# A change to a kernel

A Trainium2 kernel in raw Bass. Each change is traced through the code before it is run; then its result is given, and at the end why.

## The inputs

From the reference program:

~~~python
D_MODEL = 1024
BATCH = 1
SEQ = 256
DEPTH = 1
DEC_BATCH = 8
DEC_SEQ = 1
PAST_LEN = 2048
PAGE_SIZE = 128
D_CONV = D_MODEL
CONV_W = 3
D_SSM = D_MODEL
SSM_H = 16
SSM_GROUPS = D_SSM // SSM_H
STATE_N = 64
DT_MIN = 0.001
DT_MAX = 0.1
N_EXPERTS = 64
TOP_K = 8
N_ROUTE_GROUPS = 8
TOPK_GROUPS = 4
D_EXPERT = 256
D_SHARED = 256
ROUTED_SCALE = 2.5
LN_EPS = 1e-5
ALPHA = (2.0 * DEPTH) ** 0.25
BETA = (8.0 * DEPTH) ** -0.25
D_IN = 3 * D_CONV + D_SSM + 2 * D_MODEL
kernel_name = "hybrid_shortconv_s5_moe_decode_step"
F32 = jnp.float32
~~~

The reference program's inputs, by name, type and shape:

~~~text
x_prompt: float32 [1, 256, 1024]
x_sample: float32 [8, 1, 1024]
state_conv: float32 [1, 8, 2, 1024]
state_ssm_re: float32 [1, 8, 64, 64]
state_ssm_im: float32 [1, 8, 64, 64]
w_in: float32 [1, 1024, 6144]
b_in: float32 [1, 6144]
conv_w: float32 [1, 3, 1024]
w_conv_out: float32 [1, 1024, 1024]
a_re: float32 [1, 64, 64]
a_im: float32 [1, 64, 64]
log_dt: float32 [1, 64]
ssm_b_re: float32 [1, 64, 64, 16]
ssm_b_im: float32 [1, 64, 64, 16]
ssm_c_re: float32 [1, 64, 16, 64]
ssm_c_im: float32 [1, 64, 16, 64]
ssm_d: float32 [1, 1024]
w_glu: float32 [1, 1024, 1024]
b_glu: float32 [1, 1024]
w_ssm_out: float32 [1, 1024, 1024]
w_o: float32 [1, 1024, 1024]
ln1_g: float32 [1, 1024]
ln1_b: float32 [1, 1024]
w_router: float32 [1, 1024, 64]
router_bias: float32 [1, 64]
w_gate: float32 [1, 64, 1024, 256]
w_up: float32 [1, 64, 1024, 256]
w_down: float32 [1, 64, 256, 1024]
ws_gate: float32 [1, 1024, 256]
ws_up: float32 [1, 1024, 256]
ws_down: float32 [1, 256, 1024]
ln2_g: float32 [1, 1024]
ln2_b: float32 [1, 1024]
~~~

## The kernel

This version passes the check below. Parts that the changes do not touch are left out, as marked.

~~~python
from contextlib import ExitStack
import numpy as np
import concourse.bass as bass
from concourse import mybir
ALU = mybir.AluOpType
ACT = mybir.ActivationFunctionType
AX = mybir.AxisListType
F32 = mybir.dt.float32
I32 = mybir.dt.int32
P = 128
D = 1024
KC = D // P
LP = 256
NS = 8
T = LP + NS
G, H, N = 64, 16, 64
NT = G * N // P
PB = P // 32
SEG = 64
NSEG = LP // SEG
SS = NS // NSEG
ROW = SEG + SS
HC = KC // 2
E = 64
F = 256
FC = F // P
TOPK, RG, TOPG = 8, 8, 4
EG = E // RG
ROUTED_SCALE = 2.5
EPS = 1e-5
ALPHA = 2.0 ** 0.25
TC = 3
US, CG, XC, BG, GA, GB, CONV, GLU, SSM, OUT = (i * KC for i in range(10))
STRIPS = 10 * KC
RING = 4
UNIT = 2
UNITS = NT // UNIT
TURN_AT = 5
Y_AFTER = [CONV - 11 + 2 * c for c in range(KC)]
V_BIN = 0
V_BGLU = V_BIN + 6 * KC
V_CW = V_BGLU + KC
V_D = V_CW + 3 * KC
V_LN = V_D + KC
V_ARE = V_LN + 4 * KC
V_AIM = V_ARE + NT
V_LDT = V_AIM + NT
V_RB = V_LDT + NT
NV = V_RB + E
EXP_C = [1.0 / 5040, 1.0 / 720, 1.0 / 120, 1.0 / 24, 1.0 / 6, 0.5, 1.0, 1.0]
LN2_HI, LN2_LO = 0.693359375, -2.12194440e-4
PI2_A, PI2_B, PI2_C = 6.28125, 1.9350051879882812e-03, 3.0199159819567e-07
MAGIC = 12582912.0
GONE = -1e30
class Steps:
    def __init__(self, eng, sem):
        self.eng, self.sem, self.n = eng, sem, 0
    def did(self, ins):
        ins.then_inc(self.sem, 1)
        self.n += 1
        return self.n
    def settle(self):
        self.eng.wait_ge(self.sem, self.n)
def build(nc, x_t, w_front, vecs, b_sm, c_sm, h0, conv_state, w_router, w_gu, w_dn,
          o_y, o_conv_p, o_conv_s, o_ssm_p, o_ssm_s):
    with ExitStack() as ctx:
        def sb(name, shape, dt=F32):
            return ctx.enter_context(nc.sbuf_tensor(name, shape, dt))
        def sem(name):
            return ctx.enter_context(nc.semaphore(name))
        def carve(flat, *shapes):
            at, out = 0, []
            for shape in shapes:
                n = int(np.prod(shape))
                names = "abcd"[:len(shape)]
                v = flat[:, at:at + n].rearrange(f"p ({' '.join(names)}) -> p {' '.join(names)}", **{m: k for m, k in zip(names, shape)})
                out.append(v)
                at += n
            assert at <= flat.shape[1], (at, flat.shape)
            return out
        SL = 64
        SLOTS = 4
        PAIRS = E // 2
        BIG = float(1 << 20)
        GU_BANK = 0
        SUM_BANKS = (1, 4, 5)
        MEAN_BANK, SQUARE_BANK = (4, 7), (7, 0)
        SHARED_BANKS = (7, 4, 2, 3)
# ... lines 89 to 92 left out
        mu = sb("mu", [P, 3, T])
        sml = sb("sml", [P, 24, NT])
        cst = sb("cst", [P, KC, 2, NS])
        rounds = sb("rounds", [P, 1], I32)
        idx = sb("idx", [P, 2], mybir.dt.uint32)
        xT = sb("xT", [P, KC, T])
        us = sb("us", [P, KC, T])
        cgb = sb("cgb", [P, KC, T])
        xcb = sb("xcb", [P, KC, T])
        bgb = sb("bgb", [P, KC, T])
        ring = sb("ring", [P, RING, KC, P])
        low = sb("low", [P, 6 * D])
        high = sb("high", [P, 2 * NT * T + 4096 + 2 * NT * SEG + NT * ROW + 2 * NT * 32 + 2 * NT * NS])
        b_in_sm, bb, bT = carve(low[:], (2, NT, 32), (2, NT, 32), (2, KC, P))
        gab, gbb = carve(low[:], (KC, T), (KC, T))
        xt, prod, cosT, sinT, decay, cS, h0s = carve(
            high[:], (2, NSEG, NT, ROW), (2, 4, UNIT * LP), (NT, SEG), (NT, SEG), (NT, ROW), (2, NT, 32), (2, NT, NS))
        x_rows, xg, y_rows = carve(low[:], (2, D), (2, KC, P), (2, D))
        gu, dn, xrow, wr = carve(high[:], (SLOTS, KC, 2 * F), (SLOTS, FC, D), (TC, D), (KC, E))
        hT, sil, hT_sl, h_sl, sil_sl, scores, rt, top8, cmp, before, scores_t, logits_t = carve(
            ring[:].rearrange("p s k m -> p (s k m)"), (FC, T), (FC, T), (FC, 2 * SL), (F,), (F,),
            (TC, E), (5, TC, E), (TC, RG, 8), (TC, RG, RG), (RG, RG), (TC * P,), (T,))
        val, pos, S, iota, pk, small, group = carve(xT[:].rearrange("p k t -> p (k t)"), (TC, E, 2), (TC, E), (2, TC, 2 * SL), (SL,), (TC, E), (64,), (3, TC, RG))
        token_no, sw = carve(us[:].rearrange("p k t -> p (k t)"), (T,), (2, T))
        wr_g = y_rows[:, 1, 0:KC * E].rearrange("p (k e) -> p k e", k=KC)
        meta, dest = carve(sml[:].rearrange("p a t -> p (a t)"), (2, 2), (2, 1))
        r_, x1, sq = xcb[:], cgb[:], us[:]
        acc = xcb[:]
        tok = [P, P, NS]
        x_dram = nc.dram_tensor("x_rows_dram", [T, D], F32, kind="Internal").ap()
        tokid = small[:, 0:TC]
        router_bias = sml[0:E, 23, 0:1]
        psum = ctx.enter_context(nc.psum_tensor("banks", [P, 8, 512], F32))
        Y_BANK = (4, 7)
        s_vec, s_x, s_b, s_c, s_h0, s_cst = (sem(n) for n in ("vec_loaded", "x_loaded", "b_loaded", "c_loaded", "h0_loaded", "cst_loaded"))
        slot_loaded = [sem(f"slot{i}_loaded") for i in range(RING)]
        strips_done = sem("strips_done")
        bank_free = [sem(f"bank{i}_free") for i in range(2)]
        ident_ready = sem("ident_ready")
        before_ready = sem("before_ready")
# ... lines 133 to 137 left out
        bb_ready = sem("bb_ready")
        bt_turned = sem("bt_turned")
        bt_ready = sem("bt_ready")
        negc_ready = sem("negc_ready")
        bx_ready = sem("bx_ready")
        bx_used = sem("bx_used")
        demod_done = sem("demod_done")
        xt_made = sem("xt_made")
        rot_done = sem("rot_done")
        h_made = sem("h_made")
        fin_ready = sem("final_states_ready")
        y_ready_ssm = sem("ssm_out_ready")
        y_used = sem("ssm_out_used")
        z_ready = sem("z_ready")
        v_ready = sem("v_ready")
        u_ready = sem("u_ready")
        glu_ready = sem("glu_ready")
        m_ready = sem("m_ready")
        conv_stored = sem("conv_stored")
# ... lines 157 to 207 left out
        added = sem("added")
        y_ready = sem("y_ready")
        stored = sem("stored")
        def over_segments(table, k):
            return table[:, UNIT * k:UNIT * k + UNIT].rearrange("p (o t) s -> p o t s", o=1).broadcast_to([P, NSEG, UNIT, SEG])
        def by_segments(ap):
            return ap.rearrange("p t (g s) -> p g t s", s=SEG)
        def half_prod(k, i):
            return prod[:, k % 2, i].rearrange("p (g t s) -> p g t s", t=UNIT, s=SEG)
        def prompt_part(r, k):
            return xt[:, r, :, UNIT * k:UNIT * k + UNIT, 0:SEG]
        def samples(ap):
            return ap.rearrange("p t (g i) -> p g t i", i=SS)
        with nc.Block() as block:
            def n_rounds(eng):
                eng.wait_ge(lists_ready, 1)
                return eng.value_load(rounds[0:1, 0:1], min_val=1, max_val=5)
            @block.sync
            def _(sp):
                sp.dma_start(vec[:], vecs).then_inc(s_vec, 16)
                sp.dma_start(xT[:], x_t).then_inc(s_x, 16)
                sp.dma_start(ring[:, 0], w_front[0]).then_inc(slot_loaded[0], 16)
                sp.dma_start(b_in_sm, b_sm).then_inc(s_b, 16)
                for n in range(1, RING):
                    sp.dma_start(ring[:, n], w_front[n]).then_inc(slot_loaded[n], 16)
                sp.dma_start(h0s, h0).then_inc(s_h0, 16)
                sp.dma_start(cst[:], conv_state).then_inc(s_cst, 16)
                sp.dma_start(cS, c_sm).then_inc(s_c, 16)
                parts = [("gu", E, 3), ("dn", E, 3), ("gu", 0, 0), ("gu", 1, 1), ("dn", 0, 0), ("dn", 1, 1), ("gu", 2, 2), ("dn", 2, 2)]
                for n in range(RING, STRIPS):
                    sp.wait_ge(strips_done, n - RING + 1)
                    sp.dma_start(ring[:, n % RING], w_front[n]).then_inc(slot_loaded[n % RING], 16)
                    if n == GA + 4:
                        sp.wait_ge(u_ready, 1)
                        sp.dma_start(o_conv_p, cgb[:, :, LP - 2:LP]).then_inc(conv_stored, 16)
                        sp.dma_start(o_conv_s[:, :, 0], cst[:, :, 1]).then_inc(conv_stored, 16)
                        sp.dma_start(o_conv_s[:, :, 1], cgb[:, :, LP:T]).then_inc(conv_stored, 16)
                    if n == GLU + 2:
                        sp.wait_ge(fin_ready, 3)
                        sp.dma_start(o_ssm_p, sml[:, 18:20]).then_inc(ssm_stored, 16)
                        sp.dma_start(o_ssm_s, h0s).then_inc(ssm_stored, 16)
                        sp.wait_ge(y_ready_ssm, KC)
                        sp.dma_start(wr, w_router).then_inc(router_loaded, 16)
                    if n > GLU + 2 and n % 2 == 0 and parts:
                        kind, e, s = parts.pop(0)
                        if kind == "gu":
                            sp.dma_start(gu[:, s], w_gu[e]).then_inc(gu_in[s], 16)
                        else:
                            sp.dma_start(dn[:, s], w_dn[e]).then_inc(dn_in[s], 16)
                for c in range(TC):
# ... lines 258 to 263 left out
                R = n_rounds(sp)
# ... lines 265 to 284 left out
            def _(pool):
                st = Steps(pool, pool_own)
                st.did(pool.memset(ones[:], 1.0))
                st.settle()
                pool.affine_select(out=ident[:], in_=ones[:], pattern=[[-1, P]], compare_op=ALU.is_equal,
                                   fill=0.0, base=0, channel_multiplier=1).then_inc(ident_ready, 1)
                pool.affine_select(out=tri[:], in_=ones[:], pattern=[[1, P]], compare_op=ALU.is_gt,
                                   fill=0.0, base=0, channel_multiplier=-1).then_inc(before_ready, 1)
                pool.wait_ge(s_c, 16)
                pool.tensor_scalar(cS[:, 1], cS[:, 1], -1.0, None, ALU.mult).then_inc(negc_ready, 1)
                for k in range(UNITS):
                    pool.wait_ge(demod_done, k + 1)
                    pool.tensor_tensor(prompt_part(0, k), half_prod(k, 0), half_prod(k, 1), ALU.add)
                    pool.tensor_tensor(prompt_part(1, k), half_prod(k, 2), half_prod(k, 3), ALU.subtract).then_inc(xt_made, 1)
                for k in range(UNITS):
                    pool.wait_ge(rot_done, k + 1)
                    pool.tensor_tensor(prompt_part(0, k), half_prod(k, 0), half_prod(k, 1), ALU.subtract)
                    pool.tensor_tensor(prompt_part(1, k), half_prod(k, 2), half_prod(k, 3), ALU.add).then_inc(h_made, 1)
                pool.wait_ge(h_made, UNITS)
                for r in range(2):
                    pool.tensor_copy(samples(h0s[:, r]), xt[:, r, :, :, SEG:ROW]).then_inc(fin_ready, 1)
                pool.tensor_copy(sml[:, 18:20], xt[:, :, NSEG - 1, :, SEG - 1]).then_inc(fin_ready, 1)
                pool.wait_ge(router_loaded, 16)
                pool.wait_ge(y_ready_ssm, KC)
                for k in range(KC):
                    pool.tensor_scalar(wr_g[:, k], wr[:, k], vec[:, V_LN + k:V_LN + k + 1], None, ALU.mult).then_inc(gained, 1)
                pool.wait_ge(strips_done, STRIPS)
                pool.affine_select(out=before, in_=ones[:, 0:RG * RG].rearrange("p (g h) -> p g h", g=RG), pattern=[[1, RG], [-1, RG]],
                                   compare_op=ALU.is_gt, fill=0.0, base=0, channel_multiplier=0).then_inc(before_ready, 1)
                pool.memset(x_rows, 0.0).then_inc(gathers_cleared, 1)
                for b in range(2):
                    pool.wait_ge(bank_free[b], STRIPS // 2)
                pool.iota(iota, pattern=[[1, SL]], base=0, channel_multiplier=0, allow_small_or_imprecise_dtypes=True).then_inc(iotas_ready, 1)
                pool.iota(tokid, pattern=[[P, TC]], base=1, channel_multiplier=1, allow_small_or_imprecise_dtypes=True).then_inc(iotas_ready, 1)
# ... lines 319 to 323 left out
                def gather(u):
                    pool.sem_inc(rows_moved, 1)
                    pool.indirect_dma_start(x_rows[:, u], None, x_dram, bass.IndirectOffsetOnAxis(ap=idx[:, u:u + 1], axis=0),
                                            bounds_check=last_x, oob_is_err=False).then_inc(gathered[u], 16)
                for u in range(2):
                    pool.wait_ge(idx_ready, u + 1)
                    gather(u)
                R = n_rounds(pool)
# ... lines 332 to 338 left out
            def _(act):
                act.sem_inc(y_copied, 1)
                act.wait_ge(angles_ready, 1)
                act.activation(sml[:, 8:10], sml[:, 8:10], ACT.Sin).then_inc(sines_ready, 1)
                act.wait_ge(s_vec, 16)
                def projected(n, out, func):
                    act.wait_ge(strips_done, n + 1)
                    act.activation(out[:, n % KC], psum[:, 5 + n % 2, 0:T], func,
                                   bias=vec[:, V_BIN + n:V_BIN + n + 1]).then_inc(bank_free[n % 2], 1)
                for n in range(US, TURN_AT):
                    projected(n, us, ACT.Identity)
                act.wait_ge(bt_turned, 1)
                for r in range(2):
                    act.activation(bT[:, r].rearrange("p (a c) s -> p a (c s)", a=2), psum[:, 2 * r:2 * r + 2, :], ACT.Copy).then_inc(bt_ready, 1)
                for n in range(TURN_AT, CG):
                    projected(n, us, ACT.Identity)
                for n in range(CG, XC):
                    projected(n, cgb, ACT.Identity)
                for n in range(XC, BG):
                    projected(n, xcb, ACT.Identity)
                for n in range(BG, GA):
                    projected(n, bgb, ACT.Identity)
                for n in range(GA, GB):
                    projected(n, gab, ACT.Sigmoid)
                for n in range(GB, CONV):
                    projected(n, gbb, ACT.Sigmoid)
                act.wait_ge(y_used, KC)
                act.activation(us[:], us[:], ACT.Gelu_apprx_tanh).then_inc(z_ready, 1)
                for n in range(GLU, SSM):
                    act.wait_ge(strips_done, n + 1)
                    act.activation(xcb[:, n % KC], psum[:, 5 + n % 2, 0:T], ACT.Sigmoid,
                                   bias=vec[:, V_BGLU + n % KC:V_BGLU + n % KC + 1]).then_inc(bank_free[n % 2], 1)
                def squares(nth, src):
                    for n in range(KC):
                        act.wait_ge(centered, nth * KC + n + 1)
                        act.activation(sq[:, n], src[:, n], ACT.Square).then_inc(squared, 1)
                    act.wait_ge(var_ready, nth + 1)
                    act.activation(mu[:, 1], mu[:, 1], ACT.Sqrt).then_inc(std_ready, 1)
# ... lines 377 to 392 left out
                R = n_rounds(act)
                def rows_in(u, it):
                    act.wait_ge(turned, it)
                    act.activation(xg[:, u].rearrange("p (b k) s -> p b (k s)", b=2), psum[:, 2:4], ACT.Copy).then_inc(xg_ready, 1)
# ... lines 397 to 414 left out
            def _(dve):
                dve.sem_inc(hx_ready, 1)
                st = Steps(dve, dve_own)
                def do(ins):
                    st.did(ins)
                    st.settle()
                V = vec
                a_re, a_im, ldt = (V[:, c:c + NT] for c in (V_ARE, V_AIM, V_LDT))
                S_ = [sml[:, i] for i in range(24)]
                dt_, ard, aid, mag, lr, li, fr, fi = S_[0:8]
                sin_, cos_, t0, t1, t2, t3 = S_[8:14]
                def exp(out, x):
                    do(dve.tensor_scalar(t0, x, 1.4426950408889634, MAGIC, ALU.mult, ALU.add))
                    do(dve.tensor_scalar(t0, t0, -MAGIC, None, ALU.add))
                    do(dve.tensor_scalar(t0, t0, -126.0, 127.0, ALU.max, ALU.min))
                    do(dve.scalar_tensor_tensor(t1, t0, -LN2_HI, x, ALU.mult, ALU.add))
                    do(dve.scalar_tensor_tensor(t1, t0, -LN2_LO, t1, ALU.mult, ALU.add))
                    do(dve.tensor_scalar(t2, t1, EXP_C[0], None, ALU.mult))
                    for c in EXP_C[1:-1]:
                        do(dve.scalar_tensor_tensor(t2, t2, c, t1, ALU.add, ALU.mult))
                    do(dve.tensor_scalar(t3.bitcast(I32), t0, 127.0, 8388608.0, ALU.add, ALU.mult))
                    do(dve.scalar_tensor_tensor(out, t2, EXP_C[-1], t3, ALU.add, ALU.mult))
# ... lines 437 to 467 left out
                def wide(v, m):
                    return v.rearrange("p (t o) -> p t o", o=1).broadcast_to([P, NT, m])
# ... lines 470 to 483 left out
                while m < SEG:
# ... lines 485 to 496 left out
                    do(dve.tensor_tensor(t2, vc, vs, ALU.mult))
                    st.did(dve.tensor_tensor(wc, t0, t1, ALU.subtract))
                    do(dve.tensor_scalar(ws, t2, 2.0, None, ALU.mult))
                    vc, vs, wc, ws = wc, ws, (S_[16] if wc is S_[14] else S_[14]), (S_[17] if ws is S_[15] else S_[15])
                    m *= 2
                carry_re, carry_im = S_[20], S_[21]
                st.did(dve.tensor_tensor(carry_re, mag, vc, ALU.mult))
                st.did(dve.tensor_tensor(carry_im, mag, vs, ALU.mult))
# ... lines 505 to 509 left out
                do(dve.tensor_tensor(q[3], h0s[:, 0], wide(li, NS), ALU.mult))
                st.did(dve.tensor_tensor(xt[:, 0, :, :, SEG:ROW], samples(q[0]), samples(q[1]), ALU.subtract))
                do(dve.tensor_tensor(xt[:, 1, :, :, SEG:ROW], samples(q[2]), samples(q[3]), ALU.add))
                def turned_back(k):
                    at = slice(UNIT * k, UNIT * k + UNIT)
                    ct, sn = over_segments(cosT, k), over_segments(sinT, k)
                    if k > 1:
                        dve.wait_ge(xt_made, k - 1)
                    for r in range(2):
                        x_in = by_segments(psum[:, 2 * r:2 * r + UNIT, 0:LP])
                        with_cos, with_sin = ((0, 3), (2, 1))[r]
                        dve.wait_ge(bx_ready, 2 * k + r + 1)
                        dve.tensor_tensor(half_prod(k, with_cos), x_in, ct, ALU.mult)
                        last = dve.tensor_tensor(half_prod(k, with_sin), x_in, sn, ALU.mult)
                        if r == 1:
                            last.then_inc(demod_done, 1)
                        s_in = xt[:, r, :, at, SEG:ROW]
                        dve.tensor_tensor(s_in, s_in, samples(psum[:, 2 * r:2 * r + UNIT, LP:T]), ALU.add).then_inc(bx_used, 1)
                def decays():
                    do(dve.tensor_copy(decay, wide(mag, ROW)))
                    st.did(dve.memset(decay[:, :, 0:1], 0.0))
                    do(dve.memset(decay[:, :, SEG:ROW], 0.0))
                for k in range(UNITS):
                    turned_back(k)
                    if k == 1:
                        decays()
                dve.wait_ge(xt_made, UNITS)
                dve.wait_ge(bx_used, 2 * UNITS)
                c = [S_[i] for i in (10, 11, 12, 13)]
                for s in range(NSEG):
                    if s:
                        g_re, g_im = xt[:, 0, s - 1, :, SEG - 1], xt[:, 1, s - 1, :, SEG - 1]
                        st.did(dve.tensor_tensor(c[0], carry_re, g_re, ALU.mult))
                        st.did(dve.tensor_tensor(c[1], carry_im, g_im, ALU.mult))
                        st.did(dve.tensor_tensor(c[2], carry_re, g_im, ALU.mult))
                        do(dve.tensor_tensor(c[3], carry_im, g_re, ALU.mult))
                        st.did(dve.tensor_tensor(c[0], c[0], c[1], ALU.subtract))
                        do(dve.tensor_tensor(c[2], c[2], c[3], ALU.add))
                        x0, x1_ = xt[:, 0, s, :, 0], xt[:, 1, s, :, 0]
                        st.did(dve.tensor_tensor(x0, x0, c[0], ALU.add))
                        do(dve.tensor_tensor(x1_, x1_, c[2], ALU.add))
                    for r in range(2):
                        seg = xt[:, r, s].rearrange("p t c -> p (t c)")
                        st.did(dve.tensor_tensor_scan(seg, decay.rearrange("p t c -> p (t c)"), seg, 0.0, ALU.mult, ALU.add))
                    st.settle()
                for b in range(2):
                    dve.wait_ge(bank_free[b], BG // 2)
                dve.wait_ge(s_cst, 16)
                do(dve.tensor_tensor(cgb[:], cgb[:], xcb[:], ALU.mult))
                dve.sem_inc(u_ready, 1)
                def cw(k, n):
                    return V[:, V_CW + k * KC + n:V_CW + k * KC + n + 1]
                for n in range(KC):
                    st.did(dve.tensor_scalar(xcb[:, n], cgb[:, n], cw(2, n), None, ALU.mult))
                st.settle()
                for n in range(KC):
                    st.did(dve.scalar_tensor_tensor(xcb[:, n, 1:LP], cgb[:, n, 0:LP - 1], cw(1, n), xcb[:, n, 1:LP], ALU.mult, ALU.add))
                    st.did(dve.scalar_tensor_tensor(xcb[:, n, LP:T], cst[:, n, 1], cw(1, n), xcb[:, n, LP:T], ALU.mult, ALU.add))
                st.settle()
                for n in range(KC):
                    st.did(dve.scalar_tensor_tensor(xcb[:, n, 2:LP], cgb[:, n, 0:LP - 2], cw(0, n), xcb[:, n, 2:LP], ALU.mult, ALU.add))
                    st.did(dve.scalar_tensor_tensor(xcb[:, n, LP:T], cst[:, n, 0], cw(0, n), xcb[:, n, LP:T], ALU.mult, ALU.add))
                st.settle()
                def turned_forward(k):
                    ct, sn = over_segments(cosT, k), over_segments(sinT, k)
                    g_re, g_im = prompt_part(0, k), prompt_part(1, k)
                    if k > 1:
                        dve.wait_ge(h_made, k - 1)
                    dve.tensor_tensor(half_prod(k, 0), g_re, ct, ALU.mult)
                    dve.tensor_tensor(half_prod(k, 1), g_im, sn, ALU.mult)
                    dve.tensor_tensor(half_prod(k, 2), g_im, ct, ALU.mult)
                    dve.tensor_tensor(half_prod(k, 3), g_re, sn, ALU.mult).then_inc(rot_done, 1)
                def skip_added(c):
                    dve.wait_ge(y_ready_ssm, c + 1)
                    y = psum[:, Y_BANK[c % 2], 0:T].rearrange("p (g s) -> p g s", s=ROW)
                    u_p = us[:, c, 0:LP].rearrange("p (g s) -> p g s", s=SEG)
                    u_s = us[:, c, LP:T].rearrange("p (g i) -> p g i", i=SS)
                    skip = V[:, V_D + c:V_D + c + 1]
                    dve.scalar_tensor_tensor(u_p, u_p, skip, y[:, :, 0:SEG], ALU.mult, ALU.add)
                    dve.scalar_tensor_tensor(u_s, u_s, skip, y[:, :, SEG:ROW], ALU.mult, ALU.add).then_inc(y_used, 1)
                for k in range(UNITS):
                    turned_forward(k)
                    if k == 7:
                        for b in range(2):
                            dve.wait_ge(bank_free[b], GA // 2)
                        do(dve.tensor_tensor(xcb[:], xcb[:], bgb[:], ALU.mult))
                        dve.sem_inc(v_ready, 1)
                for c_ in range(KC):
                    if Y_AFTER[c_] < CONV:
                        skip_added(c_)
                for b in range(2):
                    dve.wait_ge(bank_free[b], CONV // 2)
                for n in range(CONV, GLU):
                    dve.wait_ge(strips_done, n + 1)
                    dve.tensor_tensor(bgb[:, n % KC], psum[:, 5 + n % 2, 0:T], gab[:, n % KC], ALU.mult).then_inc(bank_free[n % 2], 1)
                    if n in Y_AFTER:
                        skip_added(Y_AFTER.index(n))
                dve.wait_ge(z_ready, 1)
                dve.wait_ge(conv_stored, 16 * 3)
                for n in range(GLU, SSM):
                    dve.wait_ge(bank_free[n % 2], n // 2 + 1)
                    dve.tensor_tensor(cgb[:, n % KC], us[:, n % KC], xcb[:, n % KC], ALU.mult).then_inc(glu_ready, 1)
                for n in range(SSM, OUT):
                    c_ = n % KC
                    dve.wait_ge(strips_done, n + 1)
                    dve.tensor_tensor(gbb[:, c_], psum[:, 5 + n % 2, 0:T], gbb[:, c_], ALU.mult).then_inc(bank_free[n % 2], 1)
                    dve.wait_ge(bank_free[n % 2], n // 2 + 1)
                    dve.tensor_tensor(bgb[:, c_], gbb[:, c_], bgb[:, c_], ALU.add).then_inc(m_ready, 1)
                for n in range(OUT, STRIPS):
                    dve.wait_ge(strips_done, n + 1)
                    dve.scalar_tensor_tensor(xcb[:, n % KC], xT[:, n % KC], ALPHA, psum[:, 5 + n % 2, 0:T], ALU.mult, ALU.add).then_inc(bank_free[n % 2], 1)
                for b in range(2):
                    dve.wait_ge(bank_free[b], STRIPS // 2)
                def norm(nth, src):
                    dve.wait_ge(stat_out, 2 * nth + 1)
# ... lines 625 to 629 left out
                    do(dve.reciprocal(mu[:, 1], mu[:, 0]))
                    dve.sem_inc(var_ready, 1)
                    dve.wait_ge(std_ready, nth + 1)
                    do(dve.scalar_tensor_tensor(mu[:, 2], mu[:, 1], -0.5, mu[:, 0], ALU.mult, ALU.mult))
# ... lines 634 to 652 left out
                for c in range(TC):
                    for g in range(RG):
                        st.did(dve.max(top8[:, c, g], biased[:, c, g * EG:g * EG + EG]))
                st.settle()
                dve.wait_ge(before_ready, 2)
                do(dve.tensor_tensor(gs, top8[:, :, :, 0], top8[:, :, :, 1], ALU.add))
# ... lines 659 to 690 left out
                def select(u, pair, nth):
                    p2 = pos[:, :, bass.ds(pair * 2, 2)]
                    dve.tensor_tensor(S[:, u].rearrange("p c (j s) -> p c j s", j=2),
                                      iota.rearrange("p (c j s) -> p c j s", c=1, j=1).broadcast_to([P, TC, 2, SL]),
                                      p2.rearrange("p c (j s) -> p c j s", s=1).broadcast_to([P, TC, 2, SL]), ALU.is_equal).then_inc(select_ready, 1)
                    dve.wait_ge(select_ready, nth)
                    dve.tensor_scalar(p2, p2, -float(SL), None, ALU.add).then_inc(shifted, 1)
                def indices(u, base):
                    for j in range(2):
                        h = slice(SL * j, SL * j + SL)
                        dve.tensor_copy(meta[h, u], psum[h, 6, 2 * j:2 * j + 2]).then_inc(dve_idx, 1)
                    dve.wait_ge(dve_idx, base + 2)
                    dve.tensor_scalar(dest[:, u], meta[:, u, 1:2], 0.0, BIG, ALU.is_equal, ALU.mult).then_inc(dve_idx, 1)
                    dve.wait_ge(dve_idx, base + 3)
                    dve.scalar_tensor_tensor(idx[:, u:u + 1], meta[:, u, 1:2], -1.0, dest[:, u], ALU.add, ALU.add).then_inc(idx_ready, 1)
# ... lines 706 to 720 left out
                R = n_rounds(dve)
# ... lines 722 to 726 left out
                st.did(dve.memset(y_rows[:, 1], 0.0))
                st.settle()
                dve.wait_ge(shared_used, KC)
                dve.sem_inc(sw_ready, 1)
                dve.sem_inc(added, 1)
                def add(n, first):
                    dve.wait_ge(combined, first + (n + 2))
                    dve.tensor_tensor(acc[:, n], acc[:, n], psum[:, SUM_BANKS[n % 3], 0:T], ALU.add).then_inc(added, 1)
# ... lines 735 to 762 left out
            def _(pe):
                pe.wait_ge(s_x, 16)
                def strip(n, rhs, rhs_ready=None, between=None):
                    pe.wait_ge(slot_loaded[n % RING], 16 * (n // RING + 1))
                    if n >= 2:
                        pe.wait_ge(bank_free[n % 2], n // 2)
                    for k in range(KC):
                        if rhs_ready is not None:
                            pe.wait_ge(rhs_ready, k + 1)
                        ins = pe.matmul(psum[:, 5 + n % 2, 0:T], ring[:, n % RING, k], rhs[:, k], start=(k == 0), stop=(k == KC - 1))
                        if k == KC - 1:
                            ins.then_inc(strips_done, 1)
                        if between is not None:
                            between(k)
                def state_inputs(k, r):
                    c = UNIT * k // PB
                    if k % 2 == 0 and r == 0:
                        pe.wait_ge(bank_free[c % 2], c // 2 + 1)
                    if k:
                        pe.wait_ge(bx_used, 2 * (k - 1) + r + 1)
                    for j in range(UNIT):
                        i = (UNIT * k + j) % PB
                        rows = slice(32 * i, 32 * i + 32)
                        ins = pe.matmul(psum[:, 2 * r + j, 0:T], bT[rows, r, c, :], us[rows, c, :], start=True, stop=True)
                    ins.then_inc(bx_ready, 1)
                def outputs(c):
                    pe.wait_ge(h_made, PB // UNIT * (c + 1))
                    if c > 1:
                        pe.wait_ge(y_used, c - 1)
                    for r in range(2):
                        for i in range(PB):
                            ins = pe.matmul(psum[32 * i:32 * i + 32, Y_BANK[c % 2], 0:T], cS[:, r, PB * c + i], xt[:, r, :, PB * c + i],
                                            start=(r == 0), stop=(r == 1))
                    ins.then_inc(y_ready_ssm, 1)
                for n in range(US, CG):
                    if n == TURN_AT:
                        pe.wait_ge(ident_ready, 1)
                        pe.wait_ge(bb_ready, 1)
                        for r in range(2):
                            for c in range(KC):
                                ins = pe.transpose(psum[:, 2 * r + c // 4, (c % 4) * P:(c % 4) * P + P],
                                                   bb[:, r, PB * c:PB * c + PB].rearrange("p t c -> p (t c)"), ident[:])
                        ins.then_inc(bt_turned, 1)
                    strip(n, xT)
                pe.wait_ge(bt_ready, 2)
                for n in range(CG, XC):
                    def inputs_between(k, n=n):
                        if k % 2:
                            half = (n - CG) * 4 + k // 2
                            state_inputs(half // 2, half % 2)
                    strip(n, xT, between=inputs_between)
                pe.wait_ge(negc_ready, 1)
                for n in range(XC, CONV):
                    strip(n, xT)
                    if n in Y_AFTER:
                        outputs(Y_AFTER.index(n))
                pe.wait_ge(v_ready, 1)
                for n in range(CONV, GLU):
                    strip(n, xcb)
                    if n in Y_AFTER:
                        outputs(Y_AFTER.index(n))
                pe.wait_ge(z_ready, 1)
                for n in range(GLU, SSM):
                    strip(n, us)
                for n in range(SSM, OUT):
                    strip(n, cgb, rhs_ready=glu_ready if n == SSM else None)
                def column_sum(k, src, bank):
                    return pe.matmul(psum[:, bank, 0:T], ones[:], src[:, k], start=(k == 0), stop=(k == KC - 1))
                def sum_residual(k):
                    pe.wait_ge(bank_free[(OUT + k) % 2], (OUT + k) // 2 + 1)
                    return column_sum(k, r_, MEAN_BANK[0])
                for n in range(OUT, STRIPS):
                    strip(n, bgb, rhs_ready=m_ready if n == OUT else None)
                    if n > OUT:
                        sum_residual(n - 1 - OUT)
                sum_residual(KC - 1).then_inc(stat_out, 1)
                def sum_squares(nth):
                    for k in range(KC):
                        pe.wait_ge(squared, nth * KC + k + 1)
                        ins = column_sum(k, sq, SQUARE_BANK[nth])
                    ins.then_inc(stat_out, 1)
# ... lines 844 to 852 left out
                def turn_scores():
                    pe.wait_ge(scores_ready, 1)
                    for c in range(TC):
                        ins = pe.transpose(psum[:, 5, c * E:c * E + E], scores_t[0:E, c * P:c * P + P], ident[0:E, 0:E])
                    ins.then_inc(scores_turned, 1)
                def shared_in(f):
                    for k in range(KC):
                        if f == 0:
                            pe.wait_ge(x1_ready, k + 1)
                            if k == KC // 2:
                                turn_scores()
                        ins = pe.matmul(psum[:, SHARED_BANKS[f], 0:T], gu[:, 3, k, f * P:f * P + P], x1[:, k], start=(k == 0), stop=(k == KC - 1))
                    ins.then_inc(shared_gu, 1)
# ... lines 866 to 875 left out
                for c in range(TC + 1):
                    for b in range(min(c + 1, TC)):
                        ins = pe.matmul(psum[:, 6, c * E:c * E + E], tri[:] if b == c else ones[:], pk[:, b], start=(b == 0), stop=(b == min(c, TC - 1)))
                ins.then_inc(counted, 1)
                def select(u, pair):
                    for c in range(TC):
                        ins = pe.matmul(psum[:, 6, 0:4], S[:, u, c], val[:, c, bass.ds(pair * 2, 2)].rearrange("p e v -> p (e v)"), start=(c == 0), stop=(c == TC - 1))
                    ins.then_inc(selected, 1)
                def turn(u):
                    for k in range(KC):
                        ins = pe.transpose(psum[:, 2 + k // 4, (k % 4) * P:(k % 4) * P + P], x_rows[:, u, k * P:k * P + P], ident[:])
                    ins.then_inc(turned, 1)
# ... lines 888 to 902 left out
                R = n_rounds(pe)
# ... lines 904 to 907 left out
                def combine(u, first):
                    for n in range(KC):
                        if n > 2:
                            pe.wait_ge(added, first + (n - 1))
                        pe.matmul(psum[:, SUM_BANKS[n % 3], 0:T], y_rows[:, u, n * P:n * P + P], sw[:, u], start=True, stop=True).then_inc(combined, 1)
                with pe.Fori(0, R * (PAIRS // 2)) as q:
                    for u in range(2):
                        it = q * 2 + u
                        pe.wait_ge(xg_ready, it + 1)
                        for j in range(2):
                            s = 2 * u + j
                            pe.wait_ge(gu_in[s], q * 16 + (32 if s == 3 else 16))
                        for k in range(KC):
                            for j in range(2):
# ... lines 922 to 936 left out
                        for j in range(2):
                            s = 2 * u + j
                            pe.wait_ge(dn_in[s], q * 16 + (32 if s == 3 else 16))
                        pe.wait_ge(hT_ready, it + 1)
                        pe.wait_ge(added, it * KC + (KC + 1))
# ... lines 942 to 951 left out
                def sum_of_layer(k):
                    pe.wait_ge(added, last + (k + 2))
                    return column_sum(k, acc, MEAN_BANK[1])
# ... lines 955 to 963 left out
def kernel(x_prompt, x_sample, state_conv, state_ssm_re, state_ssm_im,
# ... lines 965 to 970 left out
    def a(x):
        return np.asarray(x)
    def chunks(v):
        return np.moveaxis(a(v).reshape(v.shape[:-1] + (KC, P)), -1, 0)
    def strips(w):
        return a(w).reshape(KC, P, -1, P).transpose(2, 1, 0, 3)
    def by_state(v):
        v = a(v).reshape(v.shape[:-2] + (NT, P))
        return np.moveaxis(v, -1, 0)
# ... lines 980 to 1000 left out
    def experts_in(g, u, n):
        w = np.concatenate([a(g).reshape(n, KC, P, F), a(u).reshape(n, KC, P, F)], axis=3)
        return w.transpose(0, 2, 1, 3).reshape(n, P, KC * 2 * F)
    def experts_out(w, n):
        return a(w).reshape(n, FC, P, D).transpose(0, 2, 1, 3).reshape(n, P, FC * D)
# ... lines 1006 to 1020 left out
    for name in arrays:
        arrays[name] = np.ascontiguousarray(arrays[name])
        args[name] = nc.dram_tensor(name, arrays[name].shape, F32, kind="ExternalInput").ap()
    for name, shape in outs.items():
        args[name] = nc.dram_tensor(name, shape, F32, kind="ExternalOutput").ap()
# ... lines 1026 to 1036 left out
~~~

## The check

Each version is built for the chip and then run in the instruction-level simulator with its race detector on. The run must end, and the outputs must be finite and agree with the reference within bounds. A version can fail by a data race, a semaphore race, a deadlock, NaN or inf, wrong values, a read of memory that it has not written, or a refusal by the build. The simulator fills memory that was never written with NaN and refuses most reads of bytes that still belong to an earlier tile.

## Change 1, to the kernel above

~~~diff
--- before.py
+++ after.py
@@ -36,7 +36,8 @@
 UNIT = 2
 UNITS = NT // UNIT
 TURN_AT = 5
-Y_AFTER = [CONV - 11 + 2 * c for c in range(KC)]
+X_FROM = CG + 3
+Y_AFTER = [34, 35, 37, 38, 40, 41, 43, 44]
 V_BIN = 0
 V_BGLU = V_BIN + 6 * KC
 V_CW = V_BGLU + KC
@@ -104,6 +105,7 @@
         low = sb("low", [P, 6 * D])
         high = sb("high", [P, 2 * NT * T + 4096 + 2 * NT * SEG + NT * ROW + 2 * NT * 32 + 2 * NT * NS])
         b_in_sm, bb, bT = carve(low[:], (2, NT, 32), (2, NT, 32), (2, KC, P))
+        c_re_neg = low[:, 5 * D:6 * D].rearrange("p (t h) -> p t h", h=32)
         gab, gbb = carve(low[:], (KC, T), (KC, T))
         xt, prod, cosT, sinT, decay, cS, h0s = carve(
             high[:], (2, NSEG, NT, ROW), (2, 4, UNIT * LP), (NT, SEG), (NT, SEG), (NT, ROW), (2, NT, 32), (2, NT, NS))
@@ -144,7 +146,7 @@
         demod_done = sem("demod_done")
         xt_made = sem("xt_made")
         rot_done = sem("rot_done")
-        h_made = sem("h_made")
+        scanned = sem("scanned")
         fin_ready = sem("final_states_ready")
         y_ready_ssm = sem("ssm_out_ready")
         y_used = sem("ssm_out_used")
@@ -214,6 +216,8 @@
             return ap.rearrange("p t (g s) -> p g t s", s=SEG)
         def half_prod(k, i):
             return prod[:, k % 2, i].rearrange("p (g t s) -> p g t s", t=UNIT, s=SEG)
+        def with_sine(c, u, r):
+            return prod[:, c % 2, 2 * u + r].rearrange("p (g t s) -> p g t s", t=UNIT, s=SEG)
         def prompt_part(r, k):
             return xt[:, r, :, UNIT * k:UNIT * k + UNIT, 0:SEG]
         def samples(ap):
@@ -237,13 +241,13 @@
                 for n in range(RING, STRIPS):
                     sp.wait_ge(strips_done, n - RING + 1)
                     sp.dma_start(ring[:, n % RING], w_front[n]).then_inc(slot_loaded[n % RING], 16)
-                    if n == GA + 4:
+                    if n == CONV + RING:
                         sp.wait_ge(u_ready, 1)
                         sp.dma_start(o_conv_p, cgb[:, :, LP - 2:LP]).then_inc(conv_stored, 16)
                         sp.dma_start(o_conv_s[:, :, 0], cst[:, :, 1]).then_inc(conv_stored, 16)
                         sp.dma_start(o_conv_s[:, :, 1], cgb[:, :, LP:T]).then_inc(conv_stored, 16)
                     if n == GLU + 2:
-                        sp.wait_ge(fin_ready, 3)
+                        sp.wait_ge(fin_ready, 4)
                         sp.dma_start(o_ssm_p, sml[:, 18:20]).then_inc(ssm_stored, 16)
                         sp.dma_start(o_ssm_s, h0s).then_inc(ssm_stored, 16)
                         sp.wait_ge(y_ready_ssm, KC)
@@ -296,14 +300,11 @@
                     pool.wait_ge(demod_done, k + 1)
                     pool.tensor_tensor(prompt_part(0, k), half_prod(k, 0), half_prod(k, 1), ALU.add)
                     pool.tensor_tensor(prompt_part(1, k), half_prod(k, 2), half_prod(k, 3), ALU.subtract).then_inc(xt_made, 1)
-                for k in range(UNITS):
-                    pool.wait_ge(rot_done, k + 1)
-                    pool.tensor_tensor(prompt_part(0, k), half_prod(k, 0), half_prod(k, 1), ALU.subtract)
-                    pool.tensor_tensor(prompt_part(1, k), half_prod(k, 2), half_prod(k, 3), ALU.add).then_inc(h_made, 1)
-                pool.wait_ge(h_made, UNITS)
+                pool.wait_ge(bx_ready, 2 * UNITS)
+                pool.tensor_scalar(c_re_neg, cS[:, 0], -1.0, None, ALU.mult).then_inc(negc_ready, 1)
+                pool.wait_ge(scanned, 1)
                 for r in range(2):
                     pool.tensor_copy(samples(h0s[:, r]), xt[:, r, :, :, SEG:ROW]).then_inc(fin_ready, 1)
-                pool.tensor_copy(sml[:, 18:20], xt[:, :, NSEG - 1, :, SEG - 1]).then_inc(fin_ready, 1)
                 pool.wait_ge(router_loaded, 16)
                 pool.wait_ge(y_ready_ssm, KC)
                 for k in range(KC):
@@ -552,33 +553,24 @@
                         seg = xt[:, r, s].rearrange("p t c -> p (t c)")
                         st.did(dve.tensor_tensor_scan(seg, decay.rearrange("p t c -> p (t c)"), seg, 0.0, ALU.mult, ALU.add))
                     st.settle()
-                for b in range(2):
-                    dve.wait_ge(bank_free[b], BG // 2)
-                dve.wait_ge(s_cst, 16)
-                do(dve.tensor_tensor(cgb[:], cgb[:], xcb[:], ALU.mult))
-                dve.sem_inc(u_ready, 1)
-                def cw(k, n):
-                    return V[:, V_CW + k * KC + n:V_CW + k * KC + n + 1]
-                for n in range(KC):
-                    st.did(dve.tensor_scalar(xcb[:, n], cgb[:, n], cw(2, n), None, ALU.mult))
-                st.settle()
-                for n in range(KC):
-                    st.did(dve.scalar_tensor_tensor(xcb[:, n, 1:LP], cgb[:, n, 0:LP - 1], cw(1, n), xcb[:, n, 1:LP], ALU.mult, ALU.add))
-                    st.did(dve.scalar_tensor_tensor(xcb[:, n, LP:T], cst[:, n, 1], cw(1, n), xcb[:, n, LP:T], ALU.mult, ALU.add))
-                st.settle()
-                for n in range(KC):
-                    st.did(dve.scalar_tensor_tensor(xcb[:, n, 2:LP], cgb[:, n, 0:LP - 2], cw(0, n), xcb[:, n, 2:LP], ALU.mult, ALU.add))
-                    st.did(dve.scalar_tensor_tensor(xcb[:, n, LP:T], cst[:, n, 0], cw(0, n), xcb[:, n, LP:T], ALU.mult, ALU.add))
-                st.settle()
+                dve.sem_inc(scanned, 1)
+                g_re, g_im = xt[:, 0, NSEG - 1, :, SEG - 1], xt[:, 1, NSEG - 1, :, SEG - 1]
+                cl, sl = cosT[:, :, SEG - 1], sinT[:, :, SEG - 1]
+                st.did(dve.tensor_tensor(c[0], g_re, cl, ALU.mult))
+                st.did(dve.tensor_tensor(c[1], g_im, sl, ALU.mult))
+                st.did(dve.tensor_tensor(c[2], g_im, cl, ALU.mult))
+                do(dve.tensor_tensor(c[3], g_re, sl, ALU.mult))
+                dve.tensor_tensor(S_[18], c[0], c[1], ALU.subtract).then_inc(fin_ready, 1)
+                dve.tensor_tensor(S_[19], c[2], c[3], ALU.add).then_inc(fin_ready, 1)
                 def turned_forward(k):
                     ct, sn = over_segments(cosT, k), over_segments(sinT, k)
                     g_re, g_im = prompt_part(0, k), prompt_part(1, k)
-                    if k > 1:
-                        dve.wait_ge(h_made, k - 1)
-                    dve.tensor_tensor(half_prod(k, 0), g_re, ct, ALU.mult)
-                    dve.tensor_tensor(half_prod(k, 1), g_im, sn, ALU.mult)
-                    dve.tensor_tensor(half_prod(k, 2), g_im, ct, ALU.mult)
-                    dve.tensor_tensor(half_prod(k, 3), g_re, sn, ALU.mult).then_inc(rot_done, 1)
+                    c = UNIT * k // PB
+                    u = k % (PB // UNIT)
+                    st.did(dve.tensor_tensor(with_sine(c, u, 0), g_im, sn, ALU.mult))
+                    do(dve.tensor_tensor(with_sine(c, u, 1), g_re, sn, ALU.mult))
+                    dve.tensor_tensor(g_re, g_re, ct, ALU.mult)
+                    dve.tensor_tensor(g_im, g_im, ct, ALU.mult).then_inc(rot_done, 1)
                 def skip_added(c):
                     dve.wait_ge(y_ready_ssm, c + 1)
                     y = psum[:, Y_BANK[c % 2], 0:T].rearrange("p (g s) -> p g s", s=ROW)
@@ -587,23 +579,42 @@
                     skip = V[:, V_D + c:V_D + c + 1]
                     dve.scalar_tensor_tensor(u_p, u_p, skip, y[:, :, 0:SEG], ALU.mult, ALU.add)
                     dve.scalar_tensor_tensor(u_s, u_s, skip, y[:, :, SEG:ROW], ALU.mult, ALU.add).then_inc(y_used, 1)
-                for k in range(UNITS):
-                    turned_forward(k)
-                    if k == 7:
-                        for b in range(2):
-                            dve.wait_ge(bank_free[b], GA // 2)
-                        do(dve.tensor_tensor(xcb[:], xcb[:], bgb[:], ALU.mult))
-                        dve.sem_inc(v_ready, 1)
+                def convolution():
+                    for b in range(2):
+                        dve.wait_ge(bank_free[b], BG // 2)
+                    dve.wait_ge(s_cst, 16)
+                    do(dve.tensor_tensor(cgb[:], cgb[:], xcb[:], ALU.mult))
+                    dve.sem_inc(u_ready, 1)
+                    def cw(k, n):
+                        return V[:, V_CW + k * KC + n:V_CW + k * KC + n + 1]
+                    for n in range(KC):
+                        st.did(dve.tensor_scalar(xcb[:, n], cgb[:, n], cw(2, n), None, ALU.mult))
+                    st.settle()
+                    for n in range(KC):
+                        st.did(dve.scalar_tensor_tensor(xcb[:, n, 1:LP], cgb[:, n, 0:LP - 1], cw(1, n), xcb[:, n, 1:LP], ALU.mult, ALU.add))
+                        st.did(dve.scalar_tensor_tensor(xcb[:, n, LP:T], cst[:, n, 1], cw(1, n), xcb[:, n, LP:T], ALU.mult, ALU.add))
+                    st.settle()
+                    for n in range(KC):
+                        st.did(dve.scalar_tensor_tensor(xcb[:, n, 2:LP], cgb[:, n, 0:LP - 2], cw(0, n), xcb[:, n, 2:LP], ALU.mult, ALU.add))
+                        st.did(dve.scalar_tensor_tensor(xcb[:, n, LP:T], cst[:, n, 0], cw(0, n), xcb[:, n, LP:T], ALU.mult, ALU.add))
+                    st.settle()
+                    for b in range(2):
+                        dve.wait_ge(bank_free[b], GA // 2)
+                    do(dve.tensor_tensor(xcb[:], xcb[:], bgb[:], ALU.mult))
+                    dve.sem_inc(v_ready, 1)
                 for c_ in range(KC):
-                    if Y_AFTER[c_] < CONV:
-                        skip_added(c_)
+                    if c_ > 1:
+                        skip_added(c_ - 2)
+                    for k in range(PB // UNIT * c_, PB // UNIT * (c_ + 1)):
+                        turned_forward(k)
+                convolution()
+                for c_ in (KC - 2, KC - 1):
+                    skip_added(c_)
                 for b in range(2):
                     dve.wait_ge(bank_free[b], CONV // 2)
                 for n in range(CONV, GLU):
                     dve.wait_ge(strips_done, n + 1)
                     dve.tensor_tensor(bgb[:, n % KC], psum[:, 5 + n % 2, 0:T], gab[:, n % KC], ALU.mult).then_inc(bank_free[n % 2], 1)
-                    if n in Y_AFTER:
-                        skip_added(Y_AFTER.index(n))
                 dve.wait_ge(z_ready, 1)
                 dve.wait_ge(conv_stored, 16 * 3)
                 for n in range(GLU, SSM):
@@ -786,13 +797,18 @@
                         ins = pe.matmul(psum[:, 2 * r + j, 0:T], bT[rows, r, c, :], us[rows, c, :], start=True, stop=True)
                     ins.then_inc(bx_ready, 1)
                 def outputs(c):
-                    pe.wait_ge(h_made, PB // UNIT * (c + 1))
+                    pe.wait_ge(rot_done, PB // UNIT * (c + 1))
                     if c > 1:
                         pe.wait_ge(y_used, c - 1)
+                    y = psum[:, Y_BANK[c % 2], 0:T]
+                    y_prompt = y.rearrange("p (g s) -> p g s", s=ROW)[:, :, 0:SEG]
                     for r in range(2):
                         for i in range(PB):
-                            ins = pe.matmul(psum[32 * i:32 * i + 32, Y_BANK[c % 2], 0:T], cS[:, r, PB * c + i], xt[:, r, :, PB * c + i],
-                                            start=(r == 0), stop=(r == 1))
+                            pe.matmul(y[32 * i:32 * i + 32], cS[:, r, PB * c + i], xt[:, r, :, PB * c + i], start=(r == 0), stop=False)
+                    for r in range(2):
+                        for i in range(PB):
+                            ins = pe.matmul(y_prompt[32 * i:32 * i + 32], (c_re_neg, cS[:, 1])[r][:, PB * c + i], with_sine(c, i // UNIT, r)[:, :, i % UNIT],
+                                            start=False, stop=(r == 1))
                     ins.then_inc(y_ready_ssm, 1)
                 for n in range(US, CG):
                     if n == TURN_AT:
@@ -804,23 +820,21 @@
                                                    bb[:, r, PB * c:PB * c + PB].rearrange("p t c -> p (t c)"), ident[:])
                         ins.then_inc(bt_turned, 1)
                     strip(n, xT)
-                pe.wait_ge(bt_ready, 2)
-                for n in range(CG, XC):
+                for n in range(CG, CONV):
                     def inputs_between(k, n=n):
                         if k % 2:
-                            half = (n - CG) * 4 + k // 2
+                            half = (n - X_FROM) * 4 + k // 2
                             state_inputs(half // 2, half % 2)
-                    strip(n, xT, between=inputs_between)
-                pe.wait_ge(negc_ready, 1)
-                for n in range(XC, CONV):
-                    strip(n, xT)
+                    if n == X_FROM:
+                        pe.wait_ge(bt_ready, 2)
+                    if n == Y_AFTER[0]:
+                        pe.wait_ge(negc_ready, 2)
+                    strip(n, xT, between=inputs_between if X_FROM <= n < X_FROM + KC else None)
                     if n in Y_AFTER:
                         outputs(Y_AFTER.index(n))
                 pe.wait_ge(v_ready, 1)
                 for n in range(CONV, GLU):
                     strip(n, xcb)
-                    if n in Y_AFTER:
-                        outputs(Y_AFTER.index(n))
                 pe.wait_ge(z_ready, 1)
                 for n in range(GLU, SSM):
                     strip(n, us)
~~~

### Trace

1. Hunks in order.
 - Constants: `X_FROM = CG + 3` = 11, and `Y_AFTER` becomes 34, 35, 37, 38, 40, 41, 43, 44.
 - New view `c_re_neg` = `low[:, 5120:6144]`.
 - Semaphore `h_made` is replaced by `scanned`. New view `with_sine(c, u, r)` = `prod[:, c % 2, 2u + r]`.
 - Sync: the conv stores move from n=36 to n=52, and the `fin_ready` wait goes from 3 to 4.
 - Pool: the rotation sums are removed, `c_re_neg` is made, and `negc_ready` reaches 2. The h0s copies wait on `scanned`; the `sml[:, 18:20]` copy goes.
 - Vector: the final state is computed into `S_[18]`, `S_[19]`. Rotation writes sine products to `prod` and cosine products in place in `xt`. The convolution moves late and the `skip_added` calls are reordered.
 - Tensor: `outputs` issues 16 matmuls into bank 4 or 7. State inputs run at strips 11..18.

2. Algebra. The old form was h_re = g_re·cos − g_im·sin and h_im = g_im·cos + g_re·sin, with y = C_re·h_re + (−C_im)·h_im. The first new loop gives C_re·(g_re cos) + (−C_im)·(g_im cos). The second pairs `c_re_neg` with `with_sine(...,0)` = g_im·sin, and `cS[:, 1]` (already negated) with `with_sine(...,1)` = g_re·sin. The signs agree. Sample columns SEG:ROW were never rotated and get only the first loop, as required.

3. Indices. Unit k gives c = 2k//4 = k//2 and u = k%2.
 - k=0: slot 0, entries 0 and 1. k=1: entries 2 and 3. k=5: c=2, slot 0, entries 2 and 3. k=15: c=7, slot 1, entries 2 and 3.
 - Tile i of chunk c reads entry 2·(i//2)+r, sub-tile i%2, and the matching xt tile is 4c+i = 2(2c+i//2)+i%2.
 - Each view is 4·2·64 = 512 = UNIT·LP. The moving operand is [128, 4, 64] and the output `y_prompt[32i:32i+32]` is [32, 4, 64], 256 columns inside one bank.

4. PSUM bits. Does the second loop add or overwrite? For quadrant i, r=0 has `start=True` over all 264 columns. The Trainium skill (PSUM) says this clears bank × written quadrants and sets the bits of the columns written. Quadrants i=0..3 are separate, so no start clears another's bits. Later `start=False` writes to columns 0..63, 66..129, 132..195 and 198..261 find bits set and add. Sample columns never receive `stop=True`; the skill says `last_mm` has no observable effect on hardware. How strictly the simulator treats that is not shown, a small residual risk.

5. `c_re_neg` memory. `bT` occupies 4096..6144 of `low`, so `c_re_neg` lies on `bT[:, 1]`. Who still reads it? Only `state_inputs`, whose last `bx_ready` increment is number 32; Pool executes `pool.wait_ge(bx_ready, 2 * UNITS)` = 32 first. `gab` is 0..2112 and `gbb` is 2112..4224, so neither touches 5120+. `gbb` touches `bT[:, 0]` only from strip 40, after the state inputs at 11..18 in tensor order. `wr_g` (5120..5632) overwrites `c_re_neg` later, but Pool waits `y_ready_ssm` ≥ 8. `cS[:, 0]` was loaded before Pool's `s_c` wait. PE waits `negc_ready` 2 before strip 34. The region closes.

6. `prod` reuse. `turned_forward(0)` writes slot 0, which Pool read in demodulation; DVE has passed `dve.wait_ge(xt_made, UNITS)`. Chunk 2 (units 4 and 5) rewrites slot 0, which `outputs(0)` read. Before it comes `skip_added(0)`, whose first line is `dve.wait_ge(y_ready_ssm, 1)`. Chunk 7 is preceded by `skip_added(5)`, waiting for 6, which covers chunk 5. Closed on every trip.

7. In-place xt. Could the cosine write land before the sine product reads? `do(...)` after the two sine products settles `dve_own`, so both have completed. Then `g_re` and `g_im` are each overwritten by an instruction whose input is exactly its output. PE waits `rot_done` ≥ 2(c+1), incremented on the last of the four; the skill describes VectorE as strict FIFO, and the earlier three are settled or directly in front of it on that queue. Pool copies columns SEG:ROW while DVE writes 0:SEG, disjoint elements. `outputs(c)` reads tiles 4c..4c+3 only, while DVE is on later tiles.

8. Final states. `scanned` follows `st.settle()`, so the scans are complete. `c[0..3]` use `cosT[:, :, 63]` and `sinT[:, :, 63]` with the last segment at column 63, the same elements the rotation used. `do` settles before the subtract and add, and before `turned_forward` alters xt. `c` inside `turned_forward` is a local, so the list is unharmed. `fin_ready` gets 2 from Pool and 2 from DVE; the only printed wait is 4, reachable only with all four. h0s overwritten by Pool was last read by DVE before the scans.

9. Deadlock around outputs.
 - PE after 34 and 35 needs `rot_done` 2 and 4, given without any skip.
 - After 37 it needs `rot_done` 6 and `y_used` 1; DVE runs `skip_added(0)` (needs `y_ready_ssm` 1), then units 4 and 5.
 - After 41, `outputs(5)` needs `rot_done` 12 and `y_used` 4, supplied by `skip_added(3)`.
 - After 44, `outputs(7)` needs `rot_done` 16 and `y_used` 6, supplied by `skip_added(5)`, before the convolution.
 - Scalar's `projected` calls for strips up to 47 themselves wait only on `strips_done`, so `bank_free` keeps moving as long as PE does.
 - The convolution waits `bank_free` 12 then 16, both reached by strip 31. It gives `v_ready`, on which PE waits before strip 48. Skips 6 and 7 then complete `y_used` 8 for Gelu. No cycle.

10. Sync queue. Would the `u_ready` wait starve the ring? It now stands at n=52, after `strips_done` ≥ 49, which already implies `v_ready` and so `u_ready`. DVE waits `conv_stored` 48 only before writing `cgb` in the GLU loop, and nothing printed alters `cgb` in between. At n=58 it waits `fin_ready` 4 and `y_ready_ssm` 8 before `wr` (27648..28160 of `high`, inside cS at 27200..29248) is loaded. The later gu and dn loads over xt, prod and cosT/sinT come behind the same waits, and PE's new `prod` reads precede `y_ready_ssm` 8.

11. State inputs. n=11, k=1 gives half 0. n=14, k=7 gives 15. n=18, k=7 gives 31, unit 15 with r=1. `bt_ready` 2 is waited at n=11, before any write to banks 0..3 after the transposes. `us` chunk waits reach `bank_free` 4 at most, already past. PSUM banks 4 and 7 for y: `outputs(c)` waits `y_used` c−1, so skip(c−2) has left the bank.

12. Convolution and removed waits. The moved body keeps its bank waits, `s_cst` and settles. The final `xcb *= bgb` settles before `v_ready`, and `bgb` is overwritten in the CONV loop only afterwards. Removed `h_made` waits guarded Pool's writes, which no longer exist. No printed line still names `h_made`.

13. Weighing. No fault was found. The riskiest new access is the rewrite of `prod` slot c%2 while PE may read chunk c−2, closed by `dve.wait_ge(y_ready_ssm, c + 1)` in `skip_added(c_ - 2)`. Next is `c_re_neg` over `bT[:, 1]`, closed by the `bx_ready` 32 wait. What remains is the unclosed stop flag on sample columns. The forecast is a pass.

Verdict before the run: it passes the check (chance of passing: 88 in 100).

### Result

The version passed the check.

## Why change 1 passed

A near version deadlocked:

~~~text
DeadlockException: Deadlock detected!
simulate(): machine quiescent with 29 timeline(s) still parked — deadlock:
  core 0 I-1203: parked on SemWait { wait: SyncWait { sync_type: semaphore, id: 131, ant_name: Some("ssm_out_ready"), wait_mode: sem_ge_imm, wait_value: Some(3), wait_reg: None }, receive_overhead_ns: 7 }
  core 0 I-129: parked on SemWait { wait: SyncWait { sync_type: semaphore, id: 135, ant_name: Some("u_ready"), wait_mode: sem_ge_imm, wait_value: Some(1), wait_reg: None }, receive_overhead_ns: 0 }
[cut]
~~~

From that version to this one:

~~~diff
--- before.py
+++ after.py
@@ -242,5 +242,5 @@
                     sp.wait_ge(strips_done, n - RING + 1)
                     sp.dma_start(ring[:, n % RING], w_front[n]).then_inc(slot_loaded[n % RING], 16)
-                    if n == GA + 4:
+                    if n == CONV + RING:
                         sp.wait_ge(u_ready, 1)
                         sp.dma_start(o_conv_p, cgb[:, :, LP - 2:LP]).then_inc(conv_stored, 16)
~~~

The place that could most easily have broken is Sync's wait for `u_ready`. `convolution()` now follows every `turned_forward` and `skip_added(0)` to `skip_added(5)`, so `u_ready` depends on outputs that come after later strips.

`if n == CONV + RING:` keeps it right. At n=52 Sync has passed `strips_done` 49, so strip 48 is complete. PE starts that strip only after `pe.wait_ge(v_ready, 1)`, and DVE raises `v_ready` after `u_ready`.

The near version has `if n == GA + 4:`, n=36. Sync queues strip 36 and parks at `sp.wait_ge(u_ready, 1)`, so strip 37 is never loaded. `outputs(0)` and `outputs(1)` follow strips 34 and 35, but `outputs(2)` follows strip 37. `y_ready_ssm` stops at 2, and `skip_added(2)` waits for 3. The message shows both ends: `ssm_out_ready` with wait_value 3 (I-1203) and `u_ready` with wait_value 1 (I-129). That DVE and Sync own these two waits follows from the code. DVE cannot reach `convolution()`, so the cycle closes.

The rule comes from the code: a queue that feeds the ring must not wait for a result that needs strips it has yet to load. Two other new hazards are closed by `y_ready_ssm` for `prod` and `bx_ready` 32 for `c_re_neg`.

On a chip. No chip run of this version is shown, and a pass in the simulator leaves that open.

The trace in hindsight. The forecast was right, and step 10 decided it: its chain from `strips_done` 49 through `v_ready` to `u_ready` holds on recount. Step 9 traces PE and DVE with correct values.

Step 12 is false in "Removed `h_made` waits guarded Pool's writes": DVE's `dve.wait_ge(h_made, k - 1)` guarded Pool's reads of `half_prod` before the slot was rewritten. Step 6 gives the replacement guards.

Step 7 leans on strict FIFO for the completion of the third product, which carries no increment. The run accepts it; the Trainium skill's VectorE page describes a drain between operations but denies that it makes a same-engine read-after-write safe, and says nothing of this case. Step 8's claim about readers of h0s rests partly on left-out lines. The run settles the stop-flag doubt of step 4 for the simulator.

To carry over. When work on one engine is moved later, find each load queue that waits for its result, and check that the result needs no ring strip which that queue issues after the wait.
